# A change to a kernel

A Trainium2 kernel in Tile for eight cores. Each change is traced through the code before it is run; then its result is given, and at the end why.

## The inputs

From the reference program:

~~~python
D_MODEL = 2048
BATCH = 1
SEQ = 256
DEPTH = 1
SSM_EXPAND = 2
SSM_D_INNER = SSM_EXPAND * D_MODEL
SSM_HEAD_DIM = 64
SSM_HEADS = SSM_D_INNER // SSM_HEAD_DIM
SSM_GROUPS = 8
SSM_HEADS_PER_GROUP = SSM_HEADS // SSM_GROUPS
SSM_STATE = 128
SSM_CONV = 4
SSM_CHUNK = 256
SSM_CONV_CH = SSM_D_INNER + 2 * SSM_GROUPS * SSM_STATE
ATT_HEAD_DIM = 64
ATT_HEADS = D_MODEL // (2 * ATT_HEAD_DIM)
ATT_QK = 2 * ATT_HEADS * ATT_HEAD_DIM
ATT_V = ATT_HEADS * 2 * ATT_HEAD_DIM
Q_BLOCK = 128
ROPE_THETA = 10000.0
FFN_HIDDEN = (((8 * D_MODEL + 2) // 3 + 255) // 256) * 256
IN_SIZES = (SSM_D_INNER, SSM_CONV_CH, SSM_HEADS, ATT_QK, ATT_QK, ATT_V, D_MODEL, D_MODEL)
IN_TOTAL = sum(IN_SIZES)
NORM_EPS = 1e-6
SUBLN_EPS = 1e-5
kernel_name = "hybrid_gated_ssd_diffattn_swiglu"
_drawn_inputs = setup_float32
def setup_float32(seed: int = 0) -> dict:
    key = jax.random.key(0)
    ks = jax.random.split(key, 24)
    f32 = jnp.float32
    L = DEPTH
    def normal(k, shape, scale):
        return jax.random.normal(k, shape, f32) * scale
    dt0 = jnp.exp(jax.random.uniform(ks[5], (L, SSM_HEADS), f32, math.log(1e-3), math.log(1e-1)))
    return {
        'x': normal(ks[0], (BATCH, SEQ, D_MODEL), 1.0),
        'mix_norm_w': 1.0 + normal(ks[1], (L, D_MODEL), 0.02),
        'w_in': normal(ks[2], (L, D_MODEL, IN_TOTAL), D_MODEL ** -0.5),
        'conv_w': normal(ks[3], (L, SSM_CONV, SSM_CONV_CH), SSM_CONV ** -0.5),
        'conv_b': normal(ks[4], (L, SSM_CONV_CH), 0.02),
        'dt_bias': dt0 + jnp.log(-jnp.expm1(-dt0)),
        'a_log': jnp.log(jax.random.uniform(ks[6], (L, SSM_HEADS), f32, 1.0, 16.0)),
        'd_skip': 1.0 + normal(ks[7], (L, SSM_HEADS), 0.02),
        'ssm_norm_w': 1.0 + normal(ks[8], (L, SSM_D_INNER), 0.02),
        'w_ssm_proj': normal(ks[9], (L, SSM_D_INNER, D_MODEL), SSM_D_INNER ** -0.5),
        'q_norm_w': 1.0 + normal(ks[10], (L, ATT_HEAD_DIM), 0.02),
        'k_norm_w': 1.0 + normal(ks[11], (L, ATT_HEAD_DIM), 0.02),
        'lambda_q1': normal(ks[12], (L, ATT_HEAD_DIM), 0.1),
        'lambda_k1': normal(ks[13], (L, ATT_HEAD_DIM), 0.1),
        'lambda_q2': normal(ks[14], (L, ATT_HEAD_DIM), 0.1),
        'lambda_k2': normal(ks[15], (L, ATT_HEAD_DIM), 0.1),
        'subln_w': 1.0 + normal(ks[16], (L, 2 * ATT_HEAD_DIM), 0.02),
        'w_attn_proj': normal(ks[17], (L, ATT_V, D_MODEL), ATT_V ** -0.5),
        'w_out': normal(ks[18], (L, D_MODEL, D_MODEL), D_MODEL ** -0.5),
        'ffn_norm_w': 1.0 + normal(ks[19], (L, D_MODEL), 0.02),
        'w_ffn_gate': normal(ks[20], (L, D_MODEL, FFN_HIDDEN), D_MODEL ** -0.5),
        'w_ffn_up': normal(ks[21], (L, D_MODEL, FFN_HIDDEN), D_MODEL ** -0.5),
        'w_ffn_down': normal(ks[22], (L, FFN_HIDDEN, D_MODEL), FFN_HIDDEN ** -0.5),
    }
def setup_float32(seed=0):
    import zlib
    import numpy as np
    out = dict(_drawn_inputs(seed))
    spreads = {}
    factors = {'conv_b': 4.219,
     'd_skip': 8.0,
     'ssm_norm_w': 5.824,
     'q_norm_w': 6.723,
     'k_norm_w': 7.165,
     'lambda_q2': 8.0,
     'subln_w': 7.018,
     'ffn_norm_w': 4.587}
    for name, (base, spread) in spreads.items():
        noise = np.random.default_rng([zlib.crc32(name.encode()), seed]).standard_normal(out[name].shape)
        drawn = base * np.exp(spread * noise) if base else spread * noise
        out[name] = __import__('jax').numpy.asarray(drawn.astype(out[name].dtype))
    for name, factor in factors.items():
        out[name] = (out[name] * factor).astype(out[name].dtype)
    return out
def setup_inputs():
    return {k: jnp.asarray(v).astype(jnp.bfloat16) for k, v in setup_float32(0).items()}
~~~

## The kernel

This version passes the check below. Parts that the changes do not touch are left out, as marked.

~~~python
import numpy as np
from concourse import mybir, bass
from concourse.masks import make_identity
BF = mybir.dt.bfloat16
F32 = mybir.dt.float32
F16 = mybir.dt.float16
AF = mybir.ActivationFunctionType
OP = mybir.AluOpType
AX = mybir.AxisListType
CORES = ("core_a", "core_b", "hbm")
GROUPS = [list(range(8))]
O_Z, O_XS, O_B, O_C, O_DT, O_Q, O_K, O_V, O_GS, O_GA = 0, 4096, 8192, 9216, 10240, 10304, 12352, 14400, 16448, 18496
# ... lines 13 to 26 left out
class Loader:
# ... lines 28 to 31 left out
    def grant(self, n, inst=None):
        self.credit += [inst] * n
        self.pump()
    def pump(self):
        while self.credit and len(self.tiles) < len(self.jobs):
# ... lines 37 to 40 left out
            shape, issue = self.jobs[j]
            t = self.pool.tile([128, 2112], BF, tag="w", name=f"w{j}")
            v = t[:, 0:shape[0] * shape[1]].rearrange("p (a b) -> p a b", b=shape[1])
# ... lines 44 to 46 left out
            self.tiles.append(v)
# ... lines 48 to 54 left out
def body(tc, nc, ins, outs):
    out = outs[0][0]
    rope = nc.inline_tensor(rope_table(), name="rope_tab")
    with tc.sbuf_pool(name="const", bufs=1) as cp, tc.sbuf_pool(name="wts", bufs=RING) as wp, \
            tc.sbuf_pool(name="act", bufs=1) as ap, tc.sbuf_pool(name="tmp", bufs=2) as tp, \
            tc.psum_pool(name="pacc", bufs=3) as pacc, tc.psum_pool(name="ptp", bufs=2) as ptp, \
            tc.psum_pool(name="psm", bufs=3) as psm:
        def acc(shape, name, dt=F32):
            return pacc.tile(shape, dt, tag="acc", name=name)
        def sm(shape, name, dt=F32):
            return psm.tile(shape, dt, tag="sm", name=name)
        def tps(shape, name, dt=BF):
            return ptp.tile(shape, dt, tag="tp", name=name)
        cst = cp.tile([8, 768], BF, name="cst")
        wz = cp.tile([128, 256], BF, name="wz")
        nc.vector.memset(wz[:], 0.0)
# ... lines 71 to 80 stand in the diff
        nc.scalar.dma_start(out=mixr[:], in_=ins["mix_norm_w"][0].rearrange("(r n) -> r n", n=128))
        identf = cp.tile([128, 128], F32, name="identf")
# ... lines 83 to 85 left out
        rstat = cp.tile([128, 2, 4], F32, name="rstat")
        nc.gpsimd.memset(rstat[:], 0.0)
        nhalf = cp.tile([128, 8], F32, name="nhalf")
        nc.gpsimd.memset(nhalf[:], -0.5)
# ... lines 90 to 107 left out
        nc.gpsimd.tensor_tensor(out=selb[:], in0=identf[0:24, 0:8], in1=identf[0:24, 8:16], op=OP.add)
        nc.gpsimd.tensor_tensor(out=selb[:], in0=selb[:], in1=identf[0:24, 16:24], op=OP.add)
        cmask = cp.tile([128, 384], BF, name="cmask")
        nc.gpsimd.tensor_scalar(out=cmask[:, 0:128], in0=upf[:], scalar1=0.25, scalar2=None, op0=OP.mult)
        nc.gpsimd.memset(cmask[:, 128:256], 0.25)
        nc.gpsimd.tensor_copy(out=cmask[:, 256:384], in_=cmask[:, 0:128])
# ... lines 114 to 119 stand in the diff
            names[name] = list(range(len(jobs), len(jobs) + len(js)))
            jobs.extend(js)
        def win(off, kh):
            return ((8, 256), lambda t: [nc.sync.dma_start(out=t, in_=w_in[:, 8 * kh:8 * kh + 8, bass.ds(pid * 256 + off, 256)])])
        def winq(kh):
            def issue(t):
                return [nc.sync.dma_start(out=t[:, :, 0:256], in_=w_in[:, 8 * kh:8 * kh + 8, bass.ds(pid * 256 + O_Q, 256)]),
                        nc.sync.dma_start(out=t[:, :, 256:264], in_=w_in[:, 8 * kh:8 * kh + 8, bass.ds(pid * 8 + O_DT, 8)])]
            return ((8, 264), issue)
        def win512(off, j, kh):
            return ((8, 256), lambda t: [nc.sync.dma_start(out=t, in_=w_in[:, 8 * kh:8 * kh + 8, bass.ds(pid * 512 + (off + 256 * j), 256)])])
        def winbc(kh):
            def issue(t):
                return [nc.sync.dma_start(out=t[:, :, 128 * i:128 * i + 128], in_=w_in[:, 8 * kh:8 * kh + 8, bass.ds(pid * 128 + o, 128)])
                        for i, o in enumerate((O_B, O_C))]
            return ((8, 256), issue)
        def plain(src, k0, c0=0):
            return ((8, 256), lambda t: [nc.sync.dma_start(out=t, in_=src[:, k0:k0 + 8, c0:c0 + 256])])
        add("q", [winq(kh) for kh in range(2)])
        add("k", [win(O_K, kh) for kh in range(2)])
        add("xs0", [win512(O_XS, 0, kh) for kh in range(2)])
        add("xs1", [win512(O_XS, 1, kh) for kh in range(2)])
        add("bc", [winbc(kh) for kh in range(2)])
        add("z0", [win512(O_Z, 0, kh) for kh in range(2)])
# ... lines 144 to 156 stand in the diff
            add(f"g{g}", [plain(wg, 8 * kh, 256 * g) for kh in range(2)])
            add(f"u{g}", [plain(wu, 8 * kh, 256 * g) for kh in range(2)])
        def gu2(kq):
            def issue(t):
                ks = slice(4 * kq, 4 * kq + 4)
# ... lines 162 to 165 left out
        add("gu2", [gu2(i) for i in range(4)])
# ... lines 167 to 172 left out
        add("down", [down(b) for b in range(6)])
        ld = Loader(tc, wp, jobs)
        def W(name, i):
            return ld.tiles[names[name][i]]
        def mark(name, i, inst):
            ld.grant(1, inst)
        def free(name):
            for j in names[name]:
                ld.free(j)
        rt = cp.tile([128, 2, 96], F32, name="rt")
        qkw = cp.tile([128, 2, 64], BF, name="qkw")
        dtb = cp.tile([128, 8], BF, name="dtb")
# ... lines 185 to 192 left out
        small = {
# ... lines 194 to 196 left out
            2: [(dtb[:], ins["dt_bias"][0].partition_broadcast(128)),
# ... lines 198 to 208 left out
            11: [(xo[:], lambda: xin[:, :, bass.ds(pid * 256, 256)])],
        }
        for j in range(WIN):
            ld.grant(1)
# ... lines 213 to 215 left out
        for _ in range(13):
# ... lines 217 to 219 left out
        for _ in range(13):
# ... lines 221 to 223 left out
        junk = ap.tile([128, 1024], BF, name="junk", tag="M1")
        junk2 = ap.tile([128, 1024], BF, name="junk2", tag="D1")
        def stat(eng, hf, c0, c1, i):
            if eng == "a":
                nc.scalar.activation(out=junk[:, 0:c1 - c0], in_=xt[:, hf, c0:c1], func=AF.Square, accum_out=rstat[:, hf, i:i + 1])
            else:
# ... lines 230 to 244 stand in the diff
        for hf in range(2):
            norm_h(hf)
        for hf in range(2):
            for cq in range(4):
# ... lines 249 to 253 left out
                if cq % 2 == 0 or (hf, cq) == (0, 3):
                    nc.vector.tensor_tensor(out=o, in0=t[:], in1=mixw[:, 4 * cq:4 * cq + 4].unsqueeze(2).broadcast_to([128, 4, 128]), op=OP.mult)
                else:
                    for j in range(4):
                        nc.scalar.activation(out=o[:, j, :], in_=t[:, j, :], func=AF.Copy, scale=mixw[:, 4 * cq + j:4 * cq + j + 1])
        T1 = cp.tile([128, 2, 2, 64], F16, name="T1")
        T2 = cp.tile([128, 2, 2, 64], F16, name="T2")
        for hf in range(2):
            def bc(c0):
                return rt[:, hf, c0:c0 + 32].unsqueeze(1).broadcast_to([128, 2, 32])
# ... lines 264 to 266 left out
            nc.gpsimd.tensor_tensor(out=T2[:, hf, :, 32:64], in0=qkw[:, :, 0:32], in1=bc(32), op=OP.mult)
        qkT = ap.tile([128, 4, 256], F16, name="qkT")
# ... lines 269 to 274 stand in the diff
            qp = acc([128, 264], f"qp{hf}")
            for k in range(16):
# ... lines 277 to 300 stand in the diff
                s = slice(4 * a, 4 * a + 4)
                nc.vector.tensor_tensor(out=m1[:, s, :], in0=qn[:, s, :], in1=T1[:, hf, a, :].unsqueeze(1).broadcast_to([128, 4, 64]), op=OP.mult)
                nc.vector.tensor_tensor(out=m2[:, s, 0:32], in0=qn[:, s, 32:64], in1=T2[:, hf, a, 0:32].unsqueeze(1).broadcast_to([128, 4, 32]), op=OP.mult)
                nc.vector.tensor_tensor(out=m2[:, s, 32:64], in0=qn[:, s, 0:32], in1=T2[:, hf, a, 32:64].unsqueeze(1).broadcast_to([128, 4, 32]), op=OP.mult)
            qr = tp.tile([128, 512], F16, name="qr", tag="c4")
            nc.vector.tensor_tensor(out=qr[:], in0=m1[:].rearrange("p s d -> p (s d)"), in1=m2[:].rearrange("p s d -> p (s d)"), op=OP.add)
            return qr
# ... lines 308 to 311 left out
            nc.scalar.activation(out=qkT[:, :, 128 * hf:128 * hf + 128], in_=t[:], func=AF.Copy)
# ... lines 313 to 319 stand in the diff
        for b in range(6):
# ... lines 321 to 323 left out
        conv_i = lambda tap, blk: cc[:, blk, tap:tap + 1]
# ... lines 325 to 329 left out
        nc.scalar.activation(out=ea[:], in_=alg[:], func=AF.Exp)
        dts = ap.tile([128, 2, 8], F32, name="dts")
        dtx = ap.tile([128, 2, 8], F32, name="dtx")
        nc.vector.tensor_scalar(out=dtx[:], in0=dtr[:], scalar1=-1.0, scalar2=None, op0=OP.mult)
        nc.vector.tensor_tensor(out=dtx[:], in0=dtx[:], in1=dtr[:], op=OP.min)
        nc.scalar.activation(out=dtx[:], in_=dtx[:], func=AF.Exp)
        nc.scalar.activation(out=dtx[:], in_=dtx[:], func=AF.Ln, bias=one1[:])
        nc.vector.scalar_tensor_tensor(out=dts[:], in0=dtr[:], scalar=0.0, in1=dtx[:], op0=OP.max, op1=OP.add)
# ... lines 338 to 340 left out
        nc.vector.scalar_tensor_tensor(out=dA[:], in0=dts[:], scalar=-1.0, in1=ea[:].unsqueeze(1).broadcast_to([128, 2, 8]), op0=OP.mult, op1=OP.mult)
        def bank(name):
            return acc([128, 512], name)[:, 0:256]
        def proj_blk(name, b):
            p = bank(f"p_{name}{b}")
            for k in range(16):
                m = nc.tensor.matmul(p, lhsT=W(name, k // 8)[:, k % 8, 128 * b:128 * b + 128], rhs=hT[:, k, :], start=(k == 0), stop=(k == 15))
                if b == 1 and k % 8 == 7:
                    mark(name, k // 8, m)
                    ld.free(names[name][k // 8])
            return p
        xbc = ap.tile([128, 6, 256], BF, name="xbc")
        def conv_evac(p, blk):
            a = tp.tile([128, 256], F32, name="conv_a", bufs=3)
            nc.scalar.activation(out=a[:], in_=p, func=AF.Identity, scale=conv_i(3, blk), bias=conv_i(4, blk))
            for tap in (2, 1, 0):
                sh = 3 - tap
# ... lines 358 to 364 stand in the diff
            kv = 128 * (qh + 1)
            scs = [sm([128, 256], "sc0"), sm([128, 256], "sc1")]
            nm = tp.tile([128, 2], F32, name="nm")
            for s in range(2):
                sc = scs[s]
                rows = slice(64 * s, 64 * s + 64)
                nc.tensor.matmul(sc[:, 0:kv], lhsT=qkT[rows, h, 128 * qh:128 * qh + 128], rhs=qkT[rows, 2 + h, 0:kv], start=True, stop=False)
                nc.tensor.matmul(sc[:, kv - 128:kv], lhsT=ident[:], rhs=mbias[:], start=False, stop=True)
                nc.vector.tensor_reduce(out=nm[:, s:s + 1], in_=sc[:, 0:kv], axis=AX.X, op=OP.max)
            nc.vector.tensor_scalar(out=nm[:], in0=nm[:], scalar1=-0.125, scalar2=None, op0=OP.mult)
            pr = tp.tile([128, 2, 256], BF, name="pr")
# ... lines 376 to 387 stand in the diff
            for kb in range(qh + 1):
                nc.tensor.transpose(out=t[:, kb, :], in_=scored[h, qh][:, 128 * kb:128 * kb + 128], identity=ident[:])
            nc.scalar.activation(out=wT[:, h, 0:qh + 1, 128 * qh:128 * qh + 128], in_=t[:, 0:qh + 1, :], func=AF.Copy)
        def allgather(dst, src, pattern, stream=None):
            with tc.collective(replica_groups=GROUPS, shared_outs=[dst], sems=1, stream=stream) as c:
                (recv,) = c.sems
# ... lines 394 to 405 stand in the diff
        nc.vector.tensor_copy(out=a3[:, :, 0:8], in_=acs[:])
# ... lines 407 to 412 stand in the diff
        for hf in range(2):
            nc.tensor.transpose(out=atp[:, 128 * hf:128 * hf + 128], in_=a3[:, hf, :], identity=ident[:])
        aT = ap.tile([24, 256], BF, name="aT")
        nc.scalar.activation(out=aT[:], in_=atp[:], func=AF.Copy)
        conv_evac(proj_blk("xs1", 1), 3)
        qk_tr(1, qrs[1])
        D0 = ap.tile([128, 8, 256], F32, name="D0", tag="D0")
        D1 = ap.tile([128, 8, 128], F32, name="D1", tag="D1")
        def decay(hp):
            ab = sm([128, 2, 256], "ab")
            for i in range(2):
                h = 2 * hp + i
# ... lines 425 to 438 stand in the diff
        lvv = lv[:].rearrange("p (a b) n -> p a b n", b=2)
        nc.gpsimd.tensor_tensor(out=lp[:], in0=lvv[:, :, 0, :], in1=lvv[:, :, 1, :], op=OP.mult)
        ls = cp.tile([128, 2], F32, name="ls")
        nc.vector.tensor_reduce(out=ls[:], in_=lp[:], axis=AX.X, op=OP.add)
        nc.scalar.activation(out=ls[:], in_=ls[:], func=AF.Exp)
        nlam = cp.tile([128, 1], F32, name="nlam")
        nc.vector.scalar_tensor_tensor(out=nlam[:], in0=ls[:, 1:2], scalar=-0.2, in1=ls[:, 0:1], op0=OP.add, op1=OP.subtract)
        scores(0, 0)
# ... lines 447 to 452 stand in the diff
            th = tp.tile([128, 256], F32, name="conv_t", tag="conv_t")
            nc.scalar.activation(out=th[:], in_=p, func=AF.Tanh, scale=0.5)
            nc.vector.scalar_tensor_tensor(out=sz[:, blk, :], in0=th[:], scalar=1.0, in1=p, op0=OP.add, op1=OP.mult)
        xdt = ap.tile([128, 2, 512], BF, name="xdt")
        def xdt_tr(hf):
            t = tps([128, 4, 128], "xstp")
            for b in range(4):
# ... lines 460 to 465 stand in the diff
        xdt_tr(0)
        xdt_tr(1)
        cbp = sm([128, 384], "cbp")
        nc.tensor.matmul(cbp[:, 0:256], lhsT=xbc[:, 4, 0:128], rhs=xbc[:, 5, :], start=True, stop=True)
        nc.tensor.matmul(cbp[:, 256:384], lhsT=xbc[:, 4, 128:256], rhs=xbc[:, 5, 128:256], start=True, stop=True)
        cbm = ap.tile([128, 384], BF, name="cbm")
        nc.vector.tensor_tensor(out=cbm[:], in0=cbp[:], in1=cmask[:], op=OP.mult)
        def dmul(q):
            hs = slice(4 * q, 4 * q + 4)
            nc.vector.tensor_tensor(out=M0[:, hs, :], in0=M0[:, hs, :], in1=cbm[:, 0:256].unsqueeze(1).broadcast_to([128, 4, 256]), op=OP.mult)
            nc.vector.tensor_tensor(out=M1[:, hs, :], in0=M1[:, hs, :], in1=cbm[:, 256:384].unsqueeze(1).broadcast_to([128, 4, 128]), op=OP.mult)
        dmul(0)
# ... lines 478 to 483 stand in the diff
        y2 = ap.tile([128, 4, 256], BF, name="y2")
        ysq = ap.tile([128, 4, 256], BF, name="ysq")
        def ssd_y(bp):
            yp = sm([128, 2, 256], "yp")
            for i in range(2):
                for e in range(2):
                    h = 2 * (2 * bp + i) + e
                    o = yp[64 * e:64 * e + 64, i, :]
                    nc.tensor.matmul(o, lhsT=xdt[:, 0, 64 * h:64 * h + 64], rhs=M0[:, h, :], start=True, stop=False, skip_group_check=True)
                    nc.tensor.matmul(o[:, 128:256], lhsT=xdt[:, 1, 64 * h:64 * h + 64], rhs=M1[:, h, :], start=False, stop=True, skip_group_check=True)
            for i in range(2):
                b = 2 * bp + i
                nc.vector.scalar_tensor_tensor(out=y2[:, b, :], in0=xbc[:, b, :], scalar=dskf[:, b:b + 1], in1=yp[:, i, :], op0=OP.mult, op1=OP.add)
        def yz(bp):
            s = slice(2 * bp, 2 * bp + 2)
            nc.vector.tensor_tensor(out=y2[:, s, :], in0=y2[:, s, :], in1=sz[:, s, :], op=OP.mult)
            nc.scalar.activation(out=ysq[:, s, :], in_=y2[:, s, :], func=AF.Square)
# ... lines 501 to 508 left out
        def bcast_rows(r, name, n=128):
            o = sm([128, r.shape[-1], 128], name)
            for i in range(r.shape[-1]):
                nc.tensor.matmul(o[:, i, :], lhsT=r[:, i:i + 1].broadcast_to([128, 128]), rhs=identf[:], start=True, stop=True)
            return o
        yaall, ya_t = [None] * 2, {}
        def att_o(hf):
            ts = slice(128 * hf, 128 * hf + 128)
            oT = tps([128, 2, 128], f"oT{hf}", F32)
            for h in range(2):
                for kb in range(hf + 1):
                    nc.tensor.matmul(oT[:, h, :], lhsT=vs[:, kb, 128 * h:128 * h + 128], rhs=wT[:, h, kb, ts], start=(kb == 0), stop=(kb == hf))
            osq = tp.tile([128, 2, 128], BF, name="osq")
            oTs = tp.tile([128, 2, 128], F32, name="oTs", tag="c1")
            nc.scalar.activation(out=osq[:], in_=oT[:], func=AF.Square)
            nc.scalar.activation(out=oTs[:], in_=oT[:], func=AF.Copy)
            ya_t[hf] = (oTs, osq)
        def att_r(hf):
            oTs, osq = ya_t[hf]
            osp = sm([128, 2], f"osp{hf}")
            for h in range(2):
                nc.tensor.matmul(osp[:, h:h + 1], lhsT=osq[:, h, :], rhs=ones[:, 0:1], start=True, stop=True)
            orr = tp.tile([128, 2], F32, name="orr")
            rsqrt(orr[:], osp[:], 1.0 / 128, 1e-5)
            ya_t[hf] = (oTs, orr)
        def ya_send(hf):
            oTs, orr = ya_t[hf]
            ob = bcast_rows(orr[:], f"ob{hf}")
# ... lines 537 to 544 stand in the diff
        pz = proj_blk("z1", 0)
        z_evac(pz, 2)
        wtr(1, 1)
        att_o(0)
# ... lines 549 to 552 left out
        att_r(0)
        tg = ap.tile([128, 2, 2, 256], BF, name="tg")
        def gate(name, i, hf):
            ts = slice(128 * hf, 128 * hf + 128)
# ... lines 557 to 560 left out
            nc.scalar.activation(out=tg[:, i, :, ts], in_=pg, func=AF.Tanh, scale=0.5)
# ... lines 562 to 566 left out
        for hf in range(2):
            for b in range(4):
# ... lines 569 to 588 stand in the diff
        xop = tps([128, 2, 256], "xop")
        for hf in range(2):
# ... lines 591 to 594 left out
        def ssm_part(hf):
            ts = slice(128 * hf, 128 * hf + 128)
            ps = acc([128, 2, 128], f"ps{hf}")
# ... lines 598 to 604 stand in the diff
                            ld.free(names["ssm"][k // 8])
                if j == 0:
                    yield
            ms = tp.tile([128, 2, 128], F32, name="ms", tag="c3")
            nc.vector.scalar_tensor_tensor(out=ms[:], in0=tg[:, 1, :, ts], scalar=1.0, in1=ps[:], op0=OP.add, op1=OP.mult)
            mgs["s", hf] = ms
            yield
        def att_part(hf):
            ts = slice(128 * hf, 128 * hf + 128)
            pa = acc([128, 2, 128], f"pa{hf}")
# ... lines 615 to 622 stand in the diff
            ma = tp.tile([128, 2, 128], F32, name="ma", tag="c4")
            nc.vector.scalar_tensor_tensor(out=ma[:], in0=tg[:, 0, :, ts], scalar=1.0, in1=pa[:], op0=OP.add, op1=OP.mult)
            mgs["a", hf] = ma
        def mg_send(hf):
            mg = tp.tile([128, 2, 128], BF, name="mg")
            nc.vector.tensor_tensor(out=mg[:], in0=mgs["a", hf][:], in1=mgs["s", hf][:], op=OP.add)
            mga = ap.tile([128, 8, 2, 128], BF, name=f"mgall{hf}", tag=f"yaall{hf}")
            allgather(mga[:], mg[:], "R p b t -> S p R b t", "b")
# ... lines 631 to 633 left out
        def out_part(hf, mga):
            ts = slice(128 * hf, 128 * hf + 128)
            px = acc([128, 2, 128], f"px{hf}")
            for j in range(2):
# ... lines 638 to 645 stand in the diff
            nc.vector.scalar_tensor_tensor(out=x2[:], in0=px[:], scalar=0.5, in1=xoT[:, :, ts], op0=OP.mult, op1=OP.add)
            xw = tp.tile([128, 2, 128], BF, name="xw")
            for j in range(2):
                nc.vector.tensor_scalar(out=xw[:, j, :], in0=x2[:, j, :], scalar1=cc[:, 4 + j, 5:6], scalar2=None, op0=OP.mult)
            xsq = tp.tile([128, 2, 128], BF, name="xsq")
            nc.scalar.activation(out=xsq[:], in_=x2[:], func=AF.Square)
            xb = ap.tile([128, 2, 128], BF, name=f"x2b{hf}")
            nc.vector.tensor_copy(out=xb[:], in_=x2[:])
            x2b[hf] = xb
            return xw, xsq
        def x2_send(hf, xw, xsq):
            xq = sm([128, 1], "xq")
            for j in range(2):
                nc.tensor.matmul(xq[:], lhsT=xsq[:, j, :], rhs=ones[:, 0:1], start=(j == 0), stop=(j == 1))
            xqs = tp.tile([128, 1], F32, name="xqs")
            nc.vector.tensor_copy(out=xqs[:], in_=xq[:])
            xa = xall[:, hf]
            qa = ap.tile([128, 8, 1], F32, name=f"qall{hf}")
            with tc.collective(replica_groups=GROUPS, shared_outs=[xa, qa[:]], sems=2) as c:
                r0, r1_ = c.sems
                i0 = c.remote_dma_broadcast_einops(xa, xw[:], remote_sem=r0, repeat="R p b t -> S p R b t")
                i1 = c.remote_dma_broadcast_einops(qa[:], xqs[:], remote_sem=r1_, repeat="R p f -> S p R f")
                c.wait_inc(r0, i0, acquire=[xa])
                c.wait_inc(r1_, i1, acquire=[qa[:]])
            x2all[hf] = xa
            fr = tp.tile([128, 1], F32, name="fr")
            nc.vector.tensor_reduce(out=fr[:], in_=qa[:].rearrange("p r o -> p (r o)"), axis=AX.X, op=OP.add)
            rsqrt(fr[:], fr[:], 1.0 / 2048, 1e-6)
            frs[hf] = fr
        def fr_bcast(hf):
            fb = sm([128, 128], "fb")
            nc.tensor.matmul(fb[:], lhsT=frs[hf][:].broadcast_to([128, 128]), rhs=identf[:], start=True, stop=True)
            fs = ap.tile([128, 128], F32, name=f"frs{hf}")
            nc.scalar.activation(out=fs[:], in_=fb[:], func=AF.Copy)
            frs[hf] = fs
        for _ in ssm_part(0):
# ... lines 682 to 695 stand in the diff
        aall = [[ap.tile([128, 8, n, 128], BF, name=f"aall{hf}_{i}", tag=tags[hf][i]) for i, n in enumerate((4, 2))] for hf in range(2)]
        def ffn01_mm(g, hf):
            p = acc([128, 4, 128], f"pf{g}{hf}")
            for b in range(4):
# ... lines 700 to 707 stand in the diff
            return p
        def ffn01_act(p, g, hf):
            gn = tp.tile([128, 4, 128], F32, name="gn", tag="t2a")
            nc.vector.tensor_tensor(out=gn[:], in0=p[:], in1=frs[hf][:].unsqueeze(1).broadcast_to([128, 4, 128]), op=OP.mult)
            sg = tp.tile([128, 2, 128], F32, name="sg")
            nc.scalar.activation(out=sg[:], in_=gn[:, 0:2, :], func=AF.Silu)
            nc.vector.tensor_tensor(out=aT_[hf][:, 2 * g:2 * g + 2, :], in0=sg[:], in1=gn[:, 2:4, :], op=OP.mult)
        def ffn2(hf):
            p = acc([128, 3, 128], f"pf2{hf}")
            for b, c0 in enumerate((0, 256, 128)):
# ... lines 718 to 725 stand in the diff
            nc.vector.tensor_tensor(out=gn[:, 0:3, :], in0=p[:], in1=frs[hf][:].unsqueeze(1).broadcast_to([128, 3, 128]), op=OP.mult)
            gh = tp.tile([64, 128], F32, name="gh")
            nc.vector.tensor_copy(out=gh[:], in_=gn[64:128, 2, :])
            sg = tp.tile([128, 2, 128], F32, name="sg")
            nc.scalar.activation(out=sg[:, 0, :], in_=gn[:, 0, :], func=AF.Silu)
            nc.scalar.activation(out=sg[0:64, 1, :], in_=gn[0:64, 2, :], func=AF.Silu)
            nc.vector.tensor_tensor(out=aT_[hf][:, 4, :], in0=sg[:, 0, :], in1=gn[:, 1, :], op=OP.mult)
            nc.vector.tensor_tensor(out=aT_[hf][0:64, 5, :], in0=sg[0:64, 1, :], in1=gh[:], op=OP.mult)
            nc.vector.tensor_copy(out=aT_[hf][64:128, 5, :], in_=aT_[hf][0:64, 5, :])
        def a_send(hf, i):
            src = aT_[hf][:, 0:4, :] if i == 0 else aT_[hf][:, 4:6, :]
            allgather(aall[hf][i][:], src, "R p b t -> S p R b t", "cd"[i])
# ... lines 738 to 740 left out
        px1 = out_part(1, mga1)
        p10 = ffn01_mm(1, 0)
# ... lines 743 to 756 stand in the diff
            pair = aall[hf][1][64:128, :, 1, :].rearrange("p (r e) t -> p r e t", e=2)
            nc.vector.tensor_copy(out=pair[:, :, 0, :], in_=pair[:, :, 1, :])
            oall = ap.tile([128, 8, 256], BF, name=f"oall{hf}", tag=f"yaall{hf}")
            for c0, c1 in ((0, 256),) if hf == 0 else ((0, 128), (128, 256)):
                n = c1 - c0
                po = acc([128, 512], f"po{hf}{c0}")
                for j in range(n // 128):
                    nc.tensor.matmul(po[:, 128 * j:128 * j + 128], lhsT=x2b[hf][:, c0 // 128 + j, :], rhs=ident[:], start=(j == 0), stop=False, skip_group_check=True)
                for b in range(6):
                    for r in range(8 if b < 5 else 4):
                        a = aall[hf][0][:, r, b, :] if b < 4 else aall[hf][1][:, r if b == 4 else 2 * r, b - 4, :]
# ... lines 768 to 773 stand in the diff
~~~

## The check

Each version is built for the chip and then run in the instruction-level simulator with its race detector on. The run must end, and the outputs must be finite and agree with the reference within bounds. A version can fail by a data race, a semaphore race, a deadlock, NaN or inf, wrong values, a read of memory that it has not written, or a refusal by the build. The simulator fills memory that was never written with NaN and refuses most reads of bytes that still belong to an earlier tile. Tile gives a tile its slot at its first write; tiles of one tag take their slots in the order in which the code first writes them, while other ready work may be reordered; a deadlock over slots is found when the kernel is built.

## Change 1, to the kernel above

~~~diff
--- before.py
+++ after.py
@@ -71,10 +71,10 @@
         nc.vector.memset(cst[:], 0.0)
         xt = ap.tile([128, 2, 2048], BF, name="xt", tag="big8a")
         xin = ins["x"][0].rearrange("(t p) d -> p t d", p=128)
-        xpieces = [(0, 0, 1024), (0, 1024, 2048)] + [(1, 512 * i, 512 * i + 512) for i in range(4)]
+        for hf in range(2):
+            for c0 in (0, 1024):
+                nc.sync.dma_start(out=xt[:, hf, c0:c0 + 1024], in_=xin[:, hf, c0:c0 + 1024])
         pid = nc.sync.partition_id()
-        for hf, c0, c1 in xpieces:
-            (nc.sync if hf else nc.scalar).dma_start(out=xt[:, hf, c0:c1], in_=xin[:, hf, c0:c1])
         warm_act = cp.tile([128, 1], F32, name="warm_act")
         nc.scalar.activation(out=warm_act[:], in_=wz[:, 0:1], func=AF.Exp)
         mixr = cp.tile([16, 128], BF, name="mixr")
@@ -114,6 +114,9 @@
         def rsqrt(o, i, scale, eps):
             nc.vector.tensor_scalar(out=o, in0=i, scalar1=scale, scalar2=eps, op0=OP.mult, op1=OP.add)
             nc.gpsimd.tensor_tensor(out=o, in0=o, in1=nhalf[:, 0:o.shape[-1]], op=OP.pow)
+        def rsqrt_pool(o, i, scale, eps):
+            nc.gpsimd.tensor_scalar(out=o, in0=i, scalar1=scale, scalar2=eps, op0=OP.mult, op1=OP.add)
+            nc.gpsimd.tensor_tensor(out=o, in0=o, in1=nhalf[:, 0:o.shape[-1]], op=OP.pow)
         w_in = ins["w_in"][0].rearrange("(k p) n -> p k n", p=128)
         jobs, names = [], {}
         def add(name, js):
@@ -144,13 +147,13 @@
         add("z1", [win512(O_Z, 1, kh) for kh in range(2)])
         add("v", [win(O_V, kh) for kh in range(2)])
         add("gs", [win(O_GS, kh) for kh in range(2)])
-        add("ga", [win(O_GA, kh) for kh in range(2)])
         watt = ins["w_attn_proj"][0].rearrange("(k p) n -> p k n", p=128)
         wssm = ins["w_ssm_proj"][0].rearrange("(k p) n -> p k n", p=128)
         wo = ins["w_out"][0].rearrange("(k p) n -> p k n", p=128)
         wg = ins["w_ffn_gate"][0].rearrange("(k p) n -> p k n", p=128)
         wu = ins["w_ffn_up"][0].rearrange("(k p) n -> p k n", p=128)
         add("ssm", [plain(wssm, 8 * i) for i in range(4)])
+        add("ga", [win(O_GA, kh) for kh in range(2)])
         add("att", [plain(watt, 8 * i) for i in range(2)])
         add("out", [plain(wo, 8 * i) for i in range(2)])
         for g in range(2):
@@ -230,15 +233,11 @@
                 nc.vector.scalar_tensor_tensor(out=junk2[:, 0:c1 - c0], in0=xt[:, hf, c0:c1], scalar=1.0, in1=xt[:, hf, c0:c1], op0=OP.mult, op1=OP.mult, accum_out=rstat[:, hf, i:i + 1])
         hT = ap.tile([128, 16, 256], F16, name="hT", tag="big8b")
         def norm_h(hf):
-            if hf == 0:
-                stat("v", 0, 0, 1024, 0)
-                stat("a", 0, 1024, 2048, 1)
-            else:
-                for i in range(4):
-                    stat("va"[i % 2], 1, 512 * i, 512 * i + 512, i)
+            stat("v", hf, 0, 1024, 0)
+            stat("a", hf, 1024, 2048, 1)
             rx = tp.tile([128, 1], F32, name="rx")
-            nc.vector.tensor_reduce(out=rx[:], in_=rstat[:, hf, :], axis=AX.X, op=OP.add)
-            rsqrt(rx[:], rx[:], 1.0 / 2048, 1e-6)
+            nc.gpsimd.tensor_tensor(out=rx[:], in0=rstat[:, hf, 0:1], in1=rstat[:, hf, 1:2], op=OP.add)
+            rsqrt_pool(rx[:], rx[:], 1.0 / 2048, 1e-6)
             for c in range(2):
                 nc.vector.tensor_scalar(out=xh[:, hf, 1024 * c:1024 * c + 1024], in0=xt[:, hf, 1024 * c:1024 * c + 1024], scalar1=rx[:], scalar2=None, op0=OP.mult)
         xh = ap.tile([128, 2, 2048], F16, name="xh", tag="D0")
@@ -269,6 +268,13 @@
         dtr = ap.tile([128, 2, 8], F32, name="dtr")
         qrs = []
         kps = [sm([128, 256], f"kp{hf}") for hf in range(2)]
+        def qk_stat(hf, a, src):
+            qsq = tp.tile([128, 4, 64], F32, name="qsq", tag="t2a")
+            nc.scalar.activation(out=qsq[:], in_=src, func=AF.Square)
+            rq = tp.tile([128, 4], F32, name="rq", bufs=4)
+            nc.vector.tensor_reduce(out=rq[:], in_=qsq[:], axis=AX.X, op=OP.add)
+            rsqrt_pool(rq[:], rq[:], 1.0 / 64, 1e-6)
+            return rq
         def qk_proj(hf):
             kp = kps[hf]
             ts = slice(128 * hf, 128 * hf + 128)
@@ -277,24 +283,19 @@
                 m = nc.tensor.matmul(qp[:], lhsT=hT[:, k, ts], rhs=W("q", k // 8)[:, k % 8, :], start=(k == 0), stop=(k == 15))
                 if hf == 1 and k % 8 == 7:
                     mark("q", k // 8, m)
+            srcs = [t[:, 0:256].rearrange("p (s d) -> p s d", d=64) for t in (qp, kp)]
+            nc.vector.tensor_tensor(out=dtr[:, hf, :], in0=qp[:, 256:264], in1=dtb[:], op=OP.add)
+            rqs = [qk_stat(hf, 0, srcs[0])]
             for k in range(16):
                 m = nc.tensor.matmul(kp[:], lhsT=hT[:, k, ts], rhs=W("k", k // 8)[:, k % 8, :], start=(k == 0), stop=(k == 15))
                 if hf == 1 and k % 8 == 7:
                     mark("k", k // 8, m)
-            nc.vector.tensor_tensor(out=dtr[:, hf, :], in0=qp[:, 256:264], in1=dtb[:], op=OP.add)
-            return qp
-        def qk_norm(hf, qp):
-            kp = kps[hf]
-            srcs = [qp[:, 0:256].rearrange("p (s d) -> p s d", d=64), kp[:].rearrange("p (s d) -> p s d", d=64)]
-            qsq = tp.tile([128, 8, 64], F32, name="qsq", tag="t2a")
-            rq = tp.tile([128, 8], F32, name="rq")
-            for a in range(2):
-                nc.scalar.activation(out=qsq[:, 4 * a:4 * a + 4, :], in_=srcs[a], func=AF.Square)
-            nc.vector.tensor_reduce(out=rq[:], in_=qsq[:], axis=AX.X, op=OP.add)
-            rsqrt(rq[:], rq[:], 1.0 / 64, 1e-6)
+            rqs.append(qk_stat(hf, 1, srcs[1]))
+            return srcs, rqs
+        def qk_norm(hf, srcs, rqs):
             qn = tp.tile([128, 8, 64], F16, name="qn", tag="c3")
             for a in range(2):
-                nc.vector.tensor_tensor(out=qn[:, 4 * a:4 * a + 4, :], in0=srcs[a], in1=rq[:, 4 * a:4 * a + 4].unsqueeze(2).broadcast_to([128, 4, 64]), op=OP.mult)
+                nc.vector.tensor_tensor(out=qn[:, 4 * a:4 * a + 4, :], in0=srcs[a], in1=rqs[a][:].unsqueeze(2).broadcast_to([128, 4, 64]), op=OP.mult)
             m1 = tp.tile([128, 8, 64], F16, name="m1", tag="c1")
             m2 = tp.tile([128, 8, 64], F16, name="m2", tag="c2")
             for a in range(2):
@@ -313,7 +314,7 @@
         qps = [qk_proj(0), qk_proj(1)]
         free("q")
         free("k")
-        qrs = [qk_norm(hf, qps[hf]) for hf in range(2)]
+        qrs = [qk_norm(0, *qps[0]), None]
         dskf = cp.tile([128, 4], F32, name="dskf")
         nc.gpsimd.tensor_scalar(out=dskf[:], in0=dsk[:], scalar1=0.5, scalar2=None, op0=OP.mult)
         cps = tps([128, 6, 8], "cps")
@@ -358,7 +359,11 @@
                 nc.vector.scalar_tensor_tensor(out=a[:, sh:256], in0=p[:, 0:256 - sh], scalar=conv_i(tap, blk), in1=a[:, sh:256], op0=OP.mult, op1=OP.add)
             th = tp.tile([128, 256], F32, name="conv_t", tag="conv_t")
             nc.scalar.activation(out=th[:], in_=a[:], func=AF.Tanh, scale=0.5)
-            nc.vector.scalar_tensor_tensor(out=xbc[:, blk, :], in0=th[:], scalar=1.0, in1=a[:], op0=OP.add, op1=OP.mult)
+            if blk < 4:
+                nc.gpsimd.tensor_tensor(out=th[:], in0=th[:], in1=a[:], op=OP.mult)
+                nc.gpsimd.tensor_tensor(out=xbc[:, blk, :], in0=th[:], in1=a[:], op=OP.add)
+            else:
+                nc.vector.scalar_tensor_tensor(out=xbc[:, blk, :], in0=th[:], scalar=1.0, in1=a[:], op0=OP.add, op1=OP.mult)
         wT = ap.tile([128, 2, 2, 256], BF, name="wT")
         scored = {}
         def scores(h, qh):
@@ -376,12 +381,16 @@
             rs = tp.tile([128, 2], F32, name="rs")
             for s in range(2):
                 nc.scalar.activation(out=pr[:, s, 0:kv], in_=scs[s][:, 0:kv], func=AF.Exp, scale=0.125, bias=nm[:, s:s + 1], accum_out=rs[:, s:s + 1])
+            scored[h, qh] = (pr, rs)
+        def scores_fin(h, qh):
+            kv = 128 * (qh + 1)
+            pr, rs = scored[h, qh]
             ri = tp.tile([128, 2], F32, name="ri")
             nc.vector.reciprocal(out=ri[:], in_=rs[:])
             nc.vector.tensor_tensor(out=ri[:, 1:2], in0=ri[:, 1:2], in1=nlam[:], op=OP.mult)
             wt = tp.tile([128, 256], BF, name="wt", bufs=4)
-            nc.vector.tensor_scalar(out=pr[:, 1, 0:kv], in0=pr[:, 1, 0:kv], scalar1=ri[:, 1:2], scalar2=None, op0=OP.mult)
-            nc.vector.scalar_tensor_tensor(out=wt[:, 0:kv], in0=pr[:, 0, 0:kv], scalar=ri[:, 0:1], in1=pr[:, 1, 0:kv], op0=OP.mult, op1=OP.add)
+            nc.gpsimd.tensor_tensor(out=pr[:, :, 0:kv], in0=pr[:, :, 0:kv], in1=ri[:].unsqueeze(2).broadcast_to([128, 2, kv]), op=OP.mult)
+            nc.gpsimd.tensor_tensor(out=wt[:, 0:kv], in0=pr[:, 0, 0:kv], in1=pr[:, 1, 0:kv], op=OP.add)
             scored[h, qh] = wt
         def wtr(h, qh):
             t = tps([128, 2, 128], "wtp")
@@ -394,12 +403,15 @@
                 inc = c.remote_dma_broadcast_einops(dst, src, remote_sem=recv, repeat=pattern)
                 c.wait_inc(recv, inc, acquire=[dst])
         conv_evac(proj_blk("xs0", 0), 0)
+        qrs[1] = qk_norm(1, *qps[1])
         conv_evac(proj_blk("xs0", 1), 1)
         acp = sm([128, 2, 8], "acp")
         nc.tensor.matmul(acp[:, 0, :], lhsT=upf[:], rhs=dA[:, 0, :], start=True, stop=True)
         nc.tensor.matmul(acp[:, 1, :], lhsT=onesf[:], rhs=dA[:, 0, :], start=True, stop=False)
         nc.tensor.matmul(acp[:, 1, :], lhsT=upf[:], rhs=dA[:, 1, :], start=False, stop=True)
         acs = ap.tile([128, 2, 8], F32, name="acs")
+        hp_ = tc.high_priority(offset=400)
+        hp_.__enter__()
         nc.vector.tensor_copy(out=acs[:], in_=acp[:])
         a3 = ap.tile([128, 2, 24], BF, name="a3")
         r1 = ap.tile([128, 2, 8], F32, name="r1")
@@ -407,6 +419,7 @@
         nc.vector.tensor_tensor(out=r1[:], in0=acs[:], in1=a3[:, :, 0:8], op=OP.subtract)
         nc.vector.tensor_copy(out=a3[:, :, 8:16], in_=r1[:])
         nc.vector.tensor_tensor(out=a3[:, :, 16:24], in0=r1[:], in1=a3[:, :, 8:16], op=OP.subtract)
+        hp_.__exit__(None, None, None)
         conv_evac(proj_blk("xs1", 0), 2)
         qk_tr(0, qrs[0])
         atp = tps([24, 256], "atp")
@@ -425,14 +438,18 @@
                 nc.tensor.matmul(ab[:, i, :], lhsT=selb[:, h:h + 1].broadcast_to([24, 128]), rhs=aT[:], start=True, stop=True)
             for i in range(2):
                 h = 2 * hp + i
+                if hp < 2:
+                    nc.vector.tensor_scalar(out=D0[:, h, :], in0=ab[:, i, :], scalar1=acs[:, 0, h:h + 1], scalar2=0.0, op0=OP.subtract, op1=OP.min)
+                    nc.vector.tensor_scalar(out=D1[:, h, :], in0=ab[:, i, 128:256], scalar1=acs[:, 1, h:h + 1], scalar2=0.0, op0=OP.subtract, op1=OP.min)
+                    continue
                 nc.scalar.activation(out=D0[:, h, :], in_=ab[:, i, :], func=AF.Relu, scale=-1.0, bias=acs[:, 0, h:h + 1])
                 nc.scalar.activation(out=D1[:, h, :], in_=ab[:, i, 128:256], func=AF.Relu, scale=-1.0, bias=acs[:, 1, h:h + 1])
         M0 = ap.tile([128, 8, 256], BF, name="M0", tag="M0")
         M1 = ap.tile([128, 8, 128], BF, name="M1", tag="M1")
         def dexp(q):
             hs = slice(4 * q, 4 * q + 4)
-            nc.scalar.activation(out=M0[:, hs, :], in_=D0[:, hs, :], func=AF.Exp, scale=-1.0)
-            nc.scalar.activation(out=M1[:, hs, :], in_=D1[:, hs, :], func=AF.Exp, scale=-1.0)
+            nc.scalar.activation(out=M0[:, hs, :], in_=D0[:, hs, :], func=AF.Exp, scale=1.0 - 2.0 * q)
+            nc.scalar.activation(out=M1[:, hs, :], in_=D1[:, hs, :], func=AF.Exp, scale=1.0 - 2.0 * q)
         conv_evac(proj_blk("bc", 0), 4)
         decay(0)
         lp = cp.tile([128, 2, 64], F32, name="lp")
@@ -447,6 +464,7 @@
         conv_evac(proj_blk("bc", 1), 5)
         decay(1)
         dexp(0)
+        scores_fin(0, 0)
         scores(0, 1)
         sz = ap.tile([128, 4, 256], BF, name="sz")
         def z_evac(p, blk):
@@ -460,6 +478,7 @@
                 nc.tensor.transpose(out=t[:, b, :], in_=xbc[:, b, 128 * hf:128 * hf + 128], identity=ident[:])
             nc.vector.tensor_tensor(out=xdt[:, hf, :].rearrange("p (h d) -> p h d", d=64), in0=t[:].rearrange("p b (h d) -> p (b h) d", d=64), in1=dth[:, hf, :].unsqueeze(2).broadcast_to([128, 8, 64]), op=OP.mult)
         z_evac(proj_blk("z0", 0), 0)
+        scores_fin(0, 1)
         wtr(0, 0)
         decay(2)
         scores(1, 0)
@@ -478,6 +497,7 @@
         z_evac(proj_blk("z0", 1), 1)
         decay(3)
         dexp(1)
+        scores_fin(1, 0)
         dmul(1)
         scores(1, 1)
         wtr(0, 1)
@@ -537,8 +557,9 @@
             ya = tp.tile([128, 2, 128], BF, name="ya")
             nc.vector.scalar_tensor_tensor(out=ya[:], in0=oTs[:], scalar=subw[:], in1=ob[:], op0=OP.mult, op1=OP.mult)
             yaall[hf] = ap.tile([128, 8, 2, 128], BF, name=f"yaall{hf}", tag=f"yaall{hf}")
-            allgather(yaall[hf][:], ya[:], "R p b t -> S p R b t", "b")
+            allgather(yaall[hf][:], ya[:], "R p b t -> S p R b t", "bd"[hf])
         v_proj(0)
+        scores_fin(1, 1)
         wtr(1, 0)
         ssd_y(0)
         yz(0)
@@ -569,20 +590,20 @@
                 nc.tensor.matmul(ysp[:, hf:hf + 1], lhsT=ysq[:, b, 128 * hf:128 * hf + 128], rhs=ones[:, 0:1], start=(b == 0), stop=(b == 3))
         yr = ap.tile([128, 2], F32, name="yr")
         rsqrt(yr[:], ysp[:], 1.0 / 2048, 1e-5)
+        att_o(1)
         ya_send(0)
         gate("gs", 1, 0)
+        att_r(1)
         yrb = bcast_rows(yr[:], "yrb")
         yall = ap.tile([128, 2, 8, 4, 128], BF, name="yall", tag="yall")
         def y_send(hf):
             ysend = tp.tile([128, 4, 128], BF, name="ysend", tag="c2")
             for b in range(4):
                 nc.vector.scalar_tensor_tensor(out=ysend[:, b, :], in0=y2[:, b, 128 * hf:128 * hf + 128], scalar=nw[:, b:b + 1], in1=yrb[:, hf, :], op0=OP.mult, op1=OP.mult)
-            allgather(yall[:, hf], ysend[:], "R p b t -> S p R b t", None)
+            allgather(yall[:, hf], ysend[:], "R p b t -> S p R b t", (None, "c")[hf])
         y_send(0)
-        att_o(1)
+        y_send(1)
         gate("ga", 0, 0)
-        att_r(1)
-        y_send(1)
         gate("gs", 1, 1)
         ya_send(1)
         xoT = ap.tile([128, 2, 256], BF, name="xoT")
@@ -598,7 +619,7 @@
             for j in range(2):
                 for k in range(32):
                     m = nc.tensor.matmul(ps[:, j, :], lhsT=W("ssm", k // 8)[:, k % 8, 128 * j:128 * j + 128], rhs=yall[:, hf, k // 4, k % 4, :], start=(k == 0), stop=(k == 31))
-                    if (hf, j, k) in ((0, 0, 7), (0, 0, 23), (1, 0, 31), (1, 1, 15)):
+                    if (hf, j, k) in ((0, 1, 15), (1, 0, 31), (1, 1, 31)):
                         ld.grant(1, m)
                     if j == 1 and k % 8 == 7:
                         if hf == 1:
@@ -615,8 +636,6 @@
             for j in range(2):
                 for k in range(16):
                     m = nc.tensor.matmul(pa[:, j, :], lhsT=W("att", k // 8)[:, k % 8, 128 * j:128 * j + 128], rhs=yaall[hf][:, k // 2, k % 2, :], start=(k == 0), stop=(k == 15))
-                    if (hf, j, k) == (1, 0, 7):
-                        ld.grant(1, m)
                     if j == 1 and k % 8 == 7:
                         if hf == 1:
                             ld.free(names["att"][k // 8])
@@ -638,8 +657,6 @@
                 for k in range(16):
                     m = nc.tensor.matmul(px[:, j, :], lhsT=W("out", k // 8)[:, k % 8, 128 * j:128 * j + 128], rhs=mga[:, k // 2, k % 2, :], start=(k == 0), stop=(k == 15))
                     if j == 1 and k % 8 == 7:
-                        if hf == 1 and k == 7:
-                            ld.grant(1, m)
                         if hf == 1:
                             ld.free(names["out"][k // 8])
             x2 = tp.tile([128, 2, 128], F32, name="x2")
@@ -682,14 +699,12 @@
             pass
         att_part(0)
         mga0 = mg_send(0)
+        for _ in ssm_part(1):
+            pass
+        px0 = out_part(0, mga0)
         gate("ga", 0, 1)
+        x2_send(0, *px0)
         att_part(1)
-        px0 = out_part(0, mga0)
-        s1 = ssm_part(1)
-        next(s1)
-        x2_send(0, *px0)
-        for _ in s1:
-            pass
         mga1 = mg_send(1)
         aT_ = [ap.tile([128, 6, 128], BF, name=f"aT{hf}") for hf in range(2)]
         tags = (("D0", "D1"), ("big8a", "M0"))
@@ -700,8 +715,8 @@
                 nm = f"g{g}" if b < 2 else f"u{g}"
                 for k in range(16):
                     m = nc.tensor.matmul(p[:, b, :], lhsT=W(nm, k // 8)[:, k % 8, 128 * (b % 2):128 * (b % 2) + 128], rhs=x2all[hf][:, k // 2, k % 2, :], start=(k == 0), stop=(k == 15))
-                    if k == 15 and (g, hf, b) in ((0, 0, 1), (0, 0, 3), (1, 0, 2), (1, 0, 3), (0, 1, 1)):
-                        ld.grant(1, m)
+                    if k == 15 and (g, hf, b) in ((0, 0, 2), (1, 0, 2), (1, 0, 3), (0, 1, 2), (0, 1, 3), (1, 1, 0), (1, 1, 1), (1, 1, 2)):
+                        ld.grant(2 if (g, hf) == (0, 0) else 1, m)
                     if b % 2 == 1 and k % 8 == 7:
                         if hf == 1:
                             ld.free(names[nm][k // 8])
@@ -718,8 +733,6 @@
                 for k in range(16):
                     m = nc.tensor.matmul(p[:, b, :], lhsT=W("gu2", k // 4)[:, k % 4, c0:c0 + 128], rhs=x2all[hf][:, k // 2, k % 2, :], start=(k == 0), stop=(k == 15))
                     if b == 2 and k % 4 == 3:
-                        if k == 15 and hf == 0:
-                            ld.grant(1, m)
                         if hf == 1:
                             ld.free(names["gu2"][k // 4])
             gn = tp.tile([128, 4, 128], F32, name="gn", tag="t2a")
@@ -743,14 +756,14 @@
         x2_send(1, *px1)
         ffn01_act(p10, 1, 0)
         a_send(0, 0)
-        ffn2(0)
-        a_send(0, 1)
         p01 = ffn01_mm(0, 1)
         fr_bcast(1)
         ffn01_act(p01, 0, 1)
         p11 = ffn01_mm(1, 1)
         ffn01_act(p11, 1, 1)
         a_send(1, 0)
+        ffn2(0)
+        a_send(0, 1)
         ffn2(1)
         a_send(1, 1)
         for hf in range(2):
@@ -768,6 +781,8 @@
                         nc.tensor.matmul(po[:, 0:n], lhsT=a, rhs=W("down", b)[:, r, c0:c1], start=False, stop=(b == 5 and r == 3), skip_group_check=True)
                 os_ = tp.tile([128, n], BF, name=f"os{n}")
                 nc.vector.tensor_copy(out=os_[:], in_=po[:, 0:n])
-                op = oall[:, :, :] if hf == 0 else ap.tile([128, 8, 128], BF, name=f"oall1{c0}", tag=("D1", "M1")[c0 // 128])[:]
+                op = oall[:] if hf == 0 else ap.tile([128, 8, 128], BF, name=f"oall1{c0}", tag=("M1", "M0")[c0 // 128])[:]
                 allgather(op, os_[:], "R p n -> S p R n", (None if c0 else "b"))
-                nc.sync.dma_start(out=out[128 * hf:128 * hf + 128, :].rearrange("p (r n) -> p r n", r=8)[:, :, c0:c1], in_=op)
+                if hf == 1:
+                    nc.vector.tensor_copy(out=oall[:, :, c0:c1], in_=op)
+            nc.sync.dma_start(out=out[128 * hf:128 * hf + 128, :], in_=oall[:].rearrange("p r n -> p (r n)"))
~~~

### Trace

1. The hunks, in order.
- `xt`: four loads of 1024 columns, all on sync; `pid` is read after them.
- `rsqrt_pool`: both steps on GpSimd.
- Job `ga` moves behind `ssm` in the `w` ring.
- `norm_h`: two statistics per half, summed on GpSimd.
- `qk_stat`: `qsq` shrinks to [128,4,64] (tag `t2a`), `rq` becomes [128,4] with `bufs=4`; `qk_norm(1)` moves behind the first conv block.
- `conv_evac`: GpSimd ends blocks 0 to 3.
- `scores` is split, with the last two steps of `scores_fin` on GpSimd.
- A priority region surrounds `acs`, `a3`, `r1`.
- `decay`: Vector for `hp < 2`; `dexp` changes sign per half.
- `att_o(1)`, `att_r(1)`, `y_send(1)` move earlier; streams "d" and "c" are assigned.
- Ring grants move; `ssm_part(1)`, `out_part(0)`, `ffn2(0)` are reordered.
- Output: `oall1` tiles take tags M1 and M0, are copied into `oall`, and one store goes out per half.

2. Are the x loads complete before use? (hf, c0) runs (0,0), (0,1024), (1,0), (1,1024), which covers 2×2048. `pid` is first used by the weight lambdas and by `xo`, both later in the code. Closed.

3. Does `norm_h` read an unwritten statistic? `stat("v", hf, 0, 1024, 0)` and `stat("a", hf, 1024, 2048, 1)` write columns 0 and 1, and the new add reads `rstat[:, hf, 0:1]` and `1:2`. Each span of 1024 fits `junk` and `junk2`. All operands are SBUF, so the GpSimd ban on PSUM in the Trainium skill's PSUM page is not touched.

4. `qk_stat` reads PSUM through ScalarE only; GpSimd sees `rq`, in SBUF. Four `rq` tiles live in four slots. `srcs` takes a view of `kp` before its matmuls, but a view writes nothing, and the first read, `qk_stat(hf, 1, ...)`, follows the k loop. `dtr` reads `qp` columns 256 to 264 after its sixteen matmuls.

5. Can holding `qp1` and `kp1` longer starve PSUM? `acc` has three slots: qp0, qp1, p_xs00. Block xs0/1 needs a fourth, and `qk_norm(0)` has released qp0 by then. `sm` has kp0 and kp1, and `acp` takes the third. `qk_norm(1)` needs nothing later than itself. The two `qr` tiles fill both slots of `c4` until `qk_tr`, as two tiles must. No cycle.

6. Conv on GpSimd: th becomes th·a, then th·a + a, which equals (th+1)·a. `th` and `a` are float32 SBUF tiles. The values agree with the Vector branch.

7. Is any `wt` used before `scores_fin` makes it? Calls run scores(0,0), fin(0,0), scores(0,1), fin(0,1), wtr(0,0), scores(1,0), fin(1,0), scores(1,1), wtr(0,1), fin(1,1), wtr(1,0), and later wtr(1,1). Every fin precedes its wtr. At most two `pr`/`rs` pairs are live, with bufs 2. `nlam` is computed before `scores(0, 0)`. The product is pr0·ri0 + pr1·ri1·nlam as before, with one extra bf16 rounding on pr0, which is small.

8. Decay sign: the old form is exp(−max(acs−ab, 0)); the new one for hp 0 and 1 is exp(min(ab−acs, 0)), the same. hp 0 and 1 are heads 0 to 3, exactly `dexp(0)` with scale 1.0; q=1 gives −1.0 over the Relu form. Each instruction takes one tensor input from PSUM, which is legal on Vector. The priority region touches three tiles of the bufs=1 pool, each of them an ordinary tracked producer.

9. Does the moved `att_o(1)` find its inputs? It reads `wT` (the last writer is `wtr(1, 1)`) and `vs`, whose second projection is in left-out lines. The lines between the old and new places of the call are all printed and hold no `v_proj`, so it was written earlier. `oTs` 0 and 1 fill the two slots of `c1` until the sends. `sm` order is ob0, osp1, yrb, ob1; `ob0` is consumed by `ya` before anything needs its slot. `ysend` has two slots of `c2`.

10. Grants. Removed: ssm 4, att 1, out 1, ffn01 5, ffn2 1, together 12. Added: ssm 3, then 2 at (0,0,2), and seven singles: 3 + 2 + 7 = 12. The total is kept. Jobs number 46: ssm is 18–21, ga 22–23, att 24–25, out 26–27, g0 to u1 28–35, gu2 36–39, down 40–45. If projections, v and gates each grant two, the window is 14. By the end of z1 and v there are 30 grants, covering ga before its first gate; gs makes 32, ssm 35, ga 37, (0,0) 39, (1,0) 41, (0,1) 43, (1,1) 46. `W("gu2", 3)` needs 40 and is read after 46. g1/u1 need 36 and meet 39.

11. Could the ring block itself? On that assumed window, at `ssm_part(0)` 33 are granted with 18 freed, 15 live; the old order had 34 granted there, 16 live. Even a tile that waits does so on ssm frees in `ssm_part(1)`, which needs only `yall` and loaded tiles. At later grants live tiles are 13 or 14. RING and WIN are left out, but no cycle appears.

12. Does the earlier `x2_send(0)` overwrite live data? The allocation of `xall` is left out. If it shares a slot with `hT`, the last `hT` reader, `gate("ga", 0, 1)`, still stands before it. `ms` for hf 1 takes the second `c3` slot, and `ma` likewise in `c4`. mgall0 follows `att_part(0)`, the reader of yaall0.

13. The output tags are the riskiest. `aall[1][1]` is the tile with tag M0, and oall1128 takes M0. Does the gather overwrite it while it is still read? For hf=1, c0=128, the matmuls read `aall[hf][1]`, then `os_` copies, then `allgather` first writes oall1128. All readers, c0=0 included, precede that write, so the slot release waits for them. `shared_outs=[dst]` is how a peer's write into this slot is tied to that release; the helper is the same as for earlier reused tags. oall10 follows M1, dead since `ssd_y`. Slots hold 4096 and 2048 bytes; each tile needs 2048.

14. Is the store complete? For hf=0, `oall` is filled whole. For hf=1 the copies fill columns 0–128 and 128–256 of every r before the store. Flattening (r n) gives column 256r+n, the old layout. oall for hf=1 follows mgall1, read only in `out_part(1, mga1)`.

15. The order of `ffn2(0)` after `ffn01_mm(1, 1)` changes no operand: x2all[0], frs[0] and aT_[0] all persist. Stream "c" carries y1, a(0,0), a(1,0), and "d" carries ya1, a(0,1), a(1,1), in one order on every core.

16. No fault was found. The riskiest new access is oall1128 over aall[1][1], closed by its write following the last `po` matmuls. What remains is unseen ring sizes and how streams are ordered. The forecast is a pass.

Verdict before the run: it passes the check (chance of passing: 82 in 100).

### Result

The version passed the check.

## Why change 1 passed

A near version produced NaN or inf:

~~~text
concourse.bass_interp.WorkerFailure: Worker process crashed during simulation: 1 (exit code 1), 2 (exit code 1), 3 (exit code 1), 4 (exit code 1), 5 (exit code 1), 6 (exit code 1), 7 (exit code 1), 8 (exit code 1)
Worker 1 raised bass_rust.NonfiniteError: dt.float32@ab_737_set:[[512, 128], [1, 256]]_acted has 693 nonfinite elements, 2.1148681640625%
(The other workers' errors are in this exception's `raised`, and on stderr.)
~~~

From that version to this one (the hunks that bear on the fault; 2 others are left out):

~~~diff
--- before.py
+++ after.py
@@ -420,6 +420,4 @@
         nc.vector.tensor_copy(out=a3[:, :, 8:16], in_=r1[:])
         nc.vector.tensor_tensor(out=a3[:, :, 16:24], in0=r1[:], in1=a3[:, :, 8:16], op=OP.subtract)
-        nacs = ap.tile([128, 2, 8], F32, name="nacs")
-        nc.vector.tensor_scalar(out=nacs[:], in0=acs[:], scalar1=-1.0, scalar2=None, op0=OP.mult)
         hp_.__exit__(None, None, None)
         conv_evac(proj_blk("xs1", 0), 2)
@@ -441,6 +439,16 @@
             for i in range(2):
                 h = 2 * hp + i
-                nc.scalar.activation(out=M0[:, h, :], in_=ab[:, i, :], func=AF.Exp, bias=nacs[:, 0, h:h + 1])
-                nc.scalar.activation(out=M1[:, h, :], in_=ab[:, i, 128:256], func=AF.Exp, bias=nacs[:, 1, h:h + 1])
+                if hp < 2:
+                    nc.vector.tensor_scalar(out=D0[:, h, :], in0=ab[:, i, :], scalar1=acs[:, 0, h:h + 1], scalar2=0.0, op0=OP.subtract, op1=OP.min)
+                    nc.vector.tensor_scalar(out=D1[:, h, :], in0=ab[:, i, 128:256], scalar1=acs[:, 1, h:h + 1], scalar2=0.0, op0=OP.subtract, op1=OP.min)
+                    continue
+                nc.scalar.activation(out=D0[:, h, :], in_=ab[:, i, :], func=AF.Relu, scale=-1.0, bias=acs[:, 0, h:h + 1])
+                nc.scalar.activation(out=D1[:, h, :], in_=ab[:, i, 128:256], func=AF.Relu, scale=-1.0, bias=acs[:, 1, h:h + 1])
+        M0 = ap.tile([128, 8, 256], BF, name="M0", tag="M0")
+        M1 = ap.tile([128, 8, 128], BF, name="M1", tag="M1")
+        def dexp(q):
+            hs = slice(4 * q, 4 * q + 4)
+            nc.scalar.activation(out=M0[:, hs, :], in_=D0[:, hs, :], func=AF.Exp, scale=1.0 - 2.0 * q)
+            nc.scalar.activation(out=M1[:, hs, :], in_=D1[:, hs, :], func=AF.Exp, scale=1.0 - 2.0 * q)
         conv_evac(proj_blk("bc", 0), 4)
         decay(0)
@@ -483,9 +492,10 @@
         def dmul(q):
             hs = slice(4 * q, 4 * q + 4)
-            nc.vector.scalar_tensor_tensor(out=M0[:, hs, :], in0=M0[:, hs, :], scalar=1.0, in1=cbm[:, 0:256].unsqueeze(1).broadcast_to([128, 4, 256]), op0=OP.min, op1=OP.mult)
-            nc.vector.scalar_tensor_tensor(out=M1[:, hs, :], in0=M1[:, hs, :], scalar=1.0, in1=cbm[:, 256:384].unsqueeze(1).broadcast_to([128, 4, 128]), op0=OP.min, op1=OP.mult)
+            nc.vector.tensor_tensor(out=M0[:, hs, :], in0=M0[:, hs, :], in1=cbm[:, 0:256].unsqueeze(1).broadcast_to([128, 4, 256]), op=OP.mult)
+            nc.vector.tensor_tensor(out=M1[:, hs, :], in0=M1[:, hs, :], in1=cbm[:, 256:384].unsqueeze(1).broadcast_to([128, 4, 128]), op=OP.mult)
         dmul(0)
         z_evac(proj_blk("z0", 1), 1)
         decay(3)
+        dexp(1)
         scores_fin(1, 0)
         dmul(1)
~~~

The easiest place to break was `decay` and `dexp`. Where t is earlier than s, `ab` minus `acs` is positive, because `dA` is negative and accumulates. Its exponential can overflow, although `cmask` later removes that entry. The new Vector branch ends with `scalar2=0.0, op0=OP.subtract, op1=OP.min`; the other branch uses `AF.Relu` with `scale=-1.0`. With `scale=1.0 - 2.0 * q`, the exponent passed to `AF.Exp` is never above zero.

The near version applied `func=AF.Exp, bias=nacs[:, 0, h:h + 1]` straight to `ab[:, i, :]` and clamped only in `dmul`, through `op0=OP.min`, after the exponential was written. Its message names an activated `ab` view of pattern `[[512, 128], [1, 256]]`. That fits `ab[:, i, :]`: a row of 2·256 = 512, 128 partitions, 256 columns. The 693 elements are 2.1148681640625% of 32768.

The deciding rules come from the check, which lists NaN or inf among the failures, and from the message's NonfiniteError, raised on the activation's own result: a later `min` does not excuse it. The Trainium skill's ScalarE page says that exp overflows far positive. The chip might still have clamped inf to 1 in `dmul`; not run.

The trace in hindsight. The forecast was right. Step 8 decided it by giving exp(min(ab−acs, 0)), though it treated this as algebra and did not name overflow as the danger; step 16 put the main risk in the output tags. Step 11 is false in "At later grants live tiles are 13 or 14". With its own window of 14, the grant at (1, 0, 31) makes 34 with 18 freed, so 16 live; at (1,0,2) it is 40 with 28 freed, so 12. Its argument that waiting tiles depend on ssm frees stands. Steps 10 and 11 rest on the assumed window, and step 12 on an unseen allocation. The pass settles the ring, tag and stream doubts for the simulator only.

To carry over. When a decay exponential is reordered or simplified, check that its exponent is clamped before `AF.Exp` over the entries a mask removes later too; a clamp after it leaves a written inf that the check refuses.
